# A change to a kernel

A Trainium2 kernel in Tile for eight cores. Each change is traced through the code before it is run; then its result is given, and at the end why.

## The reference

~~~python
import jax, jax.numpy as jnp
from jax import lax
import numpy as np
D_MODEL = 4096
BATCH = 1
SEQ = 256
DEPTH = 1
MEM_LEN = 256
HEAD_DIM = 128
DIL_GROUPS = ((128, 1), (512, 4), (2048, 16))
ATTN_WIDTH = 3 * D_MODEL // 8
CONV_WIDTH = 3 * D_MODEL // 8
XATTN_WIDTH = D_MODEL // 4
MIX_WIDTH = ATTN_WIDTH + CONV_WIDTH + XATTN_WIDTH
N_ATTN_HEADS = ATTN_WIDTH // HEAD_DIM
HEADS_PER_DIL = N_ATTN_HEADS // len(DIL_GROUPS)
N_XATTN_HEADS = 4
XATTN_HEAD_DIM = XATTN_WIDTH // N_XATTN_HEADS
CONV_K = 3
IN_COLS = 4 * ATTN_WIDTH + 4 * CONV_WIDTH + 2 * XATTN_WIDTH
BLOCK = 128
ROPE_THETA = 10000.0
EPS = 1e-6
NEG_INF = -1e30
kernel_name = "hybrid_dilated_conv_memory_layer"
def rms_norm(x, g):
    x32 = x.astype(jnp.float32)
    y = x32 * lax.rsqrt(jnp.mean(x32 * x32, axis=-1, keepdims=True) + EPS)
    return (y * g.astype(jnp.float32)).astype(x.dtype)
def rope(x, pos):
    half = x.shape[-1] // 2
    inv = 1.0 / (ROPE_THETA ** (jnp.arange(half, dtype=jnp.float32) / half))
    ang = pos.astype(jnp.float32)[:, None] * inv[None, :]
    cos = jnp.cos(ang)[:, None, :]
    sin = jnp.sin(ang)[:, None, :]
    x32 = x.astype(jnp.float32)
    x1, x2 = x32[..., :half], x32[..., half:]
    return jnp.concatenate([x1 * cos - x2 * sin, x2 * cos + x1 * sin], axis=-1).astype(x.dtype)
def dilated_window_attention(q, k, v, window, dilation):
    b, s, h, dh = q.shape
    steps = window // dilation
    L = s // dilation
    nb = -(-L // BLOCK)
    Lp = nb * BLOCK
    bd = b * dilation
    def to_sub(t):
        t = t.reshape(b, L, dilation, h, dh).transpose(0, 2, 1, 3, 4).reshape(bd, L, h, dh)
        return jnp.pad(t, ((0, 0), (0, Lp - L), (0, 0), (0, 0)))
    def band(t):
        tp = jnp.pad(t, ((0, 0), (BLOCK, 0), (0, 0), (0, 0))).reshape(bd, nb + 1, BLOCK, h, dh)
        return jnp.concatenate([tp[:, :-1], tp[:, 1:]], axis=2)
    qb = to_sub(q).reshape(bd, nb, BLOCK, h, dh)
    kb = band(to_sub(k))
    vb = band(to_sub(v))
    scores = jnp.einsum('znqhd,znkhd->znhqk', qb, kb,
                        preferred_element_type=jnp.float32) * (dh ** -0.5)
    qi = jnp.arange(BLOCK)[:, None]
    kk = jnp.arange(2 * BLOCK)[None, :]
    dist = qi + BLOCK - kk
    key_pos = (jnp.arange(nb)[:, None, None] - 1) * BLOCK + kk[None]
    valid = (dist >= 0) & (dist <= steps) & (key_pos >= 0)
    scores = jnp.where(valid[None, :, None], scores, NEG_INF)
    lse = jax.nn.logsumexp(scores, axis=-1)
    p = jnp.exp(scores - lse[..., None])
    out = jnp.einsum('znhqk,znkhd->znqhd', p.astype(v.dtype), vb)
    out = out.reshape(b, dilation, Lp, h, dh)[:, :, :L].transpose(0, 2, 1, 3, 4).reshape(b, s, h, dh)
    lse = lse.transpose(0, 1, 3, 2).reshape(b, dilation, Lp, h)[:, :, :L]
    lse = lse.transpose(0, 2, 1, 3).reshape(b, s, h)
    return out, lse
def short_conv(u, w):
    s = u.shape[1]
    up = jnp.pad(u, ((0, 0), (CONV_K - 1, 0), (0, 0)))
    y = up[:, 0:s] * w[0]
    for j in range(1, CONV_K):
        y = y + up[:, j:j + s] * w[j]
    return y
def memory_cross_attention(q, mk, mv):
    scores = jnp.einsum('bshd,bmhd->bhsm', q, mk,
                        preferred_element_type=jnp.float32) * (q.shape[-1] ** -0.5)
    p = jax.nn.softmax(scores, axis=-1)
    return jnp.einsum('bhsm,bmhd->bshd', p.astype(mv.dtype), mv)
def setup_float32(seed: int = 0) -> dict:
    key = jax.random.key(0)
    ks = jax.random.split(key, 10)
    f32 = jnp.float32
    x = jax.random.normal(ks[0], (BATCH, SEQ, D_MODEL), f32)
    mem = jax.random.normal(ks[1], (BATCH, MEM_LEN, D_MODEL), f32)
    pre_norm = 1.0 + 0.05 * jax.random.normal(ks[2], (DEPTH, D_MODEL), f32)
    w_in = jax.random.normal(ks[3], (DEPTH, D_MODEL, IN_COLS), f32) * D_MODEL ** -0.5
    conv_w = jax.random.normal(ks[4], (DEPTH, CONV_K, CONV_WIDTH), f32) * CONV_K ** -0.5
    mem_norm = 1.0 + 0.05 * jax.random.normal(ks[5], (DEPTH, D_MODEL), f32)
    w_mem_kv = jax.random.normal(ks[6], (DEPTH, D_MODEL, 2 * XATTN_WIDTH), f32) * D_MODEL ** -0.5
    w_out = jax.random.normal(ks[7], (DEPTH, MIX_WIDTH, D_MODEL), f32) * MIX_WIDTH ** -0.5
    post_norm = 1.0 + 0.05 * jax.random.normal(ks[8], (DEPTH, D_MODEL), f32)
    return {"x": x, "mem": mem, "pre_norm": pre_norm, "w_in": w_in, "conv_w": conv_w,
            "mem_norm": mem_norm, "w_mem_kv": w_mem_kv, "w_out": w_out,
            "post_norm": post_norm}
def reference_float32(x, mem, pre_norm, w_in, conv_w, mem_norm, w_mem_kv, w_out, post_norm):
    b, s, _ = x.shape
    m_len = mem.shape[1]
    pos = jnp.arange(s)
    mem_pos = jnp.arange(m_len)
    sizes = (ATTN_WIDTH,) * 4 + (CONV_WIDTH,) * 4 + (XATTN_WIDTH,) * 2
    split_pts = [int(c) for c in np.cumsum(sizes)[:-1]]
    for layer in range(DEPTH):
        h = rms_norm(x, pre_norm[layer])
        proj = h @ w_in[layer]
        q_a, k_a, v_a, z_a, u_c, b_c, c_c, z_c, q_x, z_x = jnp.split(proj, split_pts, axis=-1)
        q_a = rope(q_a.reshape(b, s, N_ATTN_HEADS, HEAD_DIM), pos)
        k_a = rope(k_a.reshape(b, s, N_ATTN_HEADS, HEAD_DIM), pos)
        v_a = v_a.reshape(b, s, N_ATTN_HEADS, HEAD_DIM)
        outs, lses = [], []
        for g, (window, dil) in enumerate(DIL_GROUPS):
            sl = slice(g * HEADS_PER_DIL, (g + 1) * HEADS_PER_DIL)
            o, l = dilated_window_attention(q_a[:, :, sl], k_a[:, :, sl], v_a[:, :, sl], window, dil)
            outs.append(o)
            lses.append(l)
        o = jnp.stack(outs, axis=2)
        alpha = jax.nn.softmax(jnp.stack(lses, axis=2), axis=2)
        y_attn = (o * alpha[..., None].astype(o.dtype)).reshape(b, s, ATTN_WIDTH)
        y_attn = y_attn * jax.nn.silu(z_a)
        y_conv = b_c * short_conv(c_c * u_c, conv_w[layer]) * jax.nn.silu(z_c)
        mkv = rms_norm(mem, mem_norm[layer]) @ w_mem_kv[layer]
        mk, mv = jnp.split(mkv, 2, axis=-1)
        mk = rope(mk.reshape(b, m_len, N_XATTN_HEADS, XATTN_HEAD_DIM), mem_pos)
        mv = mv.reshape(b, m_len, N_XATTN_HEADS, XATTN_HEAD_DIM)
        qx = rope(q_x.reshape(b, s, N_XATTN_HEADS, XATTN_HEAD_DIM), pos + m_len)
        y_x = memory_cross_attention(qx, mk, mv).reshape(b, s, XATTN_WIDTH) * jax.nn.silu(z_x)
        y = jnp.concatenate([y_attn, y_conv, y_x], axis=-1) @ w_out[layer]
        x = x + rms_norm(y, post_norm[layer])
    return x
_drawn_inputs = setup_float32
def setup_float32(seed=0):
    import zlib
    import numpy as np
    out = dict(_drawn_inputs(seed))
    spreads = {}
    factors = {'mem_norm': 8.0}
    for name, (base, spread) in spreads.items():
        noise = np.random.default_rng([zlib.crc32(name.encode()), seed]).standard_normal(out[name].shape)
        drawn = base * np.exp(spread * noise) if base else spread * noise
        out[name] = __import__('jax').numpy.asarray(drawn.astype(out[name].dtype))
    for name, factor in factors.items():
        out[name] = (out[name] * factor).astype(out[name].dtype)
    return out
def setup_inputs():
    return {k: jnp.asarray(v).astype(jnp.bfloat16) for k, v in setup_float32(0).items()}
def reference(**inputs):
    out = reference_float32(**{k: v.astype(jnp.float32) for k, v in inputs.items()})
    return jax.tree.map(lambda v: v.astype(jnp.bfloat16), out)
~~~

## The kernel

This version passes the check below. Parts that the changes do not touch are left out, as marked.

~~~python
from contextlib import ExitStack
import ml_dtypes
import numpy as np
import concourse.bass as bass
from concourse import mybir
from concourse.libnrt import (
    PhysicalAddress,
    get_dma_mask_from_physical,
    logical_to_physical_core_id,
# ... lines 10 to 15 stand in the diff
POOL = mybir.EngineType.Pool
EPS = 1e-6
D = 4096
S = 256
KT = 32
def input_shard_spec():
    chip = ("core_a", "core_b", "hbm")
    return {
        "w_out": (None, None, chip),
        "post_norm": (None, chip),
        "mem": (None, None, chip),
        "mem_norm": (None, chip),
    }
def _rope_tables():
    def cs(half, pos):
        inv = 1.0 / (10000.0 ** (np.arange(half, dtype=np.float64) / half))
        ang = inv[:, None] * np.asarray(pos, np.float64)[None, :]
        return np.cos(ang), np.sin(ang)
    pos = np.arange(S)
    c, s = cs(64, pos)
    ca = np.concatenate([c, c], 0)
    sa = np.concatenate([-s, s], 0)
    cx, sx = cs(128, pos + S)
    cm, sm = cs(128, pos)
    one, zero = np.ones((128, S)), np.zeros((128, S))
    per_m = [
        np.stack([ca, sa, cx, sx, one, zero]),
        np.stack([ca, sa, cx, sx, one, zero]),
# ... lines 44 to 50 stand in the diff
    for h in range(2):
        i = np.arange(128)[:, None] + 128 * h
        for g, dil in enumerate((1, 4, 16)):
            d = i - j
            ok = (d >= 0) & (d % dil == 0) & (d // dil <= 128)
            out[h, :, g, :] = np.where(ok, 0.0, -1e30)
    return out.reshape(2, 128, 3 * S)
def _arm_targets(arm):
    node = arm.node_id_4
    r = arm.logical % 8
    chip = arm.logical - r
    got = {}
    for q in range(4):
        ph = logical_to_physical_core_id(chip + r - r % 4 + q, node, trn_type="TRN2")
        got[q] = (
            PhysicalAddress.from_phys(ph),
            get_dma_mask_from_physical(int(arm) % 128, ph),
        )
    return r, got
def _split_engines(masks, counts):
    taken, got = 0, []
    for mask, n in zip(masks, counts):
        free = [e for e in range(16) if mask >> e & 1 and not taken >> e & 1][:n]
        assert len(free) == n, (masks, counts)
        m = sum(1 << e for e in free)
        taken |= m
        got.append(m)
    return got
def kernel(tc, ins, outs):
    nc = tc.nc
    x = ins["x"][0]
    mem = ins["mem"][0]
    w_in = ins["w_in"][0]
    w_mkv = ins["w_mem_kv"][0]
    w_out = ins["w_out"][0]
    conv_w = ins["conv_w"][0]
    pre = ins["pre_norm"]
    memn = ins["mem_norm"]
    post = ins["post_norm"]
    out = outs[0][0]
    groups = [list(range(8))]
    rope_d = nc.inline_tensor(_rope_tables(), name="rope_tabs")
    mask_d = nc.inline_tensor(_masks().astype(ml_dtypes.bfloat16), name="mask_tabs")
# ... lines 94 to 102 stand in the diff
        big = es.enter_context(tc.sbuf_pool(name="big", bufs=1))
        work = es.enter_context(tc.sbuf_pool(name="work", bufs=2))
        one = es.enter_context(tc.sbuf_pool(name="one", bufs=1))
        psum = es.enter_context(tc.psum_pool(name="ps", bufs=6))
        psum_t = es.enter_context(tc.psum_pool(name="pst", bufs=2))
        can1 = one.tile([128, 2816], BF, name="can1")
# ... lines 109 to 135 stand in the diff
        m_v = mem.rearrange("(t p) d -> p t d", p=128)
        wa = w_in[:, 0:6144].rearrange("(kt p) (m g s c) -> p kt m g s c", p=128, m=4, g=3, s=2)
        wx = w_in[:, 12288:14336].rearrange("(kt p) (q s b c) -> p kt q s b c", p=128, q=2, s=2, b=2)
        wm = w_mkv.rearrange("(kt p) (q s b c) -> p kt q s b c", p=128, q=2, s=2, b=2)
        wc = w_in[:, 6144:12288].rearrange("(kt p) (s c) -> p kt s c", p=128, s=4)
        wo = w_out.rearrange("(kt p) c -> p kt c", p=128)
# ... lines 142 to 147 stand in the diff
        for c in range(8):
# ... lines 149 to 155 stand in the diff
            for g in range(3):
                nc.sync.dma_start(
                    out=w[:, :, g * 256 : (g + 1) * 256],
                    in_=wa[:, ks, bass.ds(m_s, 1), g, bass.ds(s_s, 1), :].rearrange(
                        "p k o i d -> p k (o i d)"
                    ),
                )
            nc.sync.dma_start(
                out=w[:, :, 768:1024],
                in_=wx[
                    :, ks, bass.ds(mq_s, 1), bass.ds(s_s, 1), bass.ds(h_s, 1), :
# ... lines 167 to 177 stand in the diff
        w2 = []
        for c in range(2):
            w = wpool.tile([128, 16, 256], BF, name="w")
            nc.sync.dma_start(
                out=w[:],
                in_=wm[
                    :, 16 * c : 16 * c + 16, bass.ds(1 - mq_s, 1), bass.ds(s_s, 1),
                    bass.ds(h_s, 1), :,
                ].rearrange("p k o i b d -> p k (o i b d)"),
            )
            w2.append(w)
        w3 = []
# ... lines 190 to 206 stand in the diff
                nc.sync.dma_start(out=w[:], in_=wo[:, 0:8, :])
            elif c == 1:
                nc.sync.dma_start(out=w[:, 0:4], in_=wo[:, 8:12, :])
# ... lines 210 to 223 stand in the diff
            tp = psum_t.tile([128, 4, S], BF, name="tp")
            for k in range(4):
                for t in range(2):
                    col = c0 + k * 128
                    nc.tensor.transpose(
                        tp[:, k, t * 128 : (t + 1) * 128], src[:, t, col : col + 128], ident[:]
                    )
            nc.vector.tensor_tensor(
                out=dst, in0=tp[:], in1=g.unsqueeze(2).to_broadcast([128, 4, S]), op=ALU.mult
            )
        acc1 = [psum.tile([128, 2, S], F32, name="acc") for _ in range(4)]
        for c in range(8):
            transpose_in(xn, c * 512, xT[:, 4 * c : 4 * c + 4, :], gT[:, 4 * c : 4 * c + 4])
            for k in range(4):
                kk = 4 * c + k
                for u in range(8):
                    nc.tensor.matmul(
                        acc1[u // 2][:, u % 2, :],
                        lhsT=w1[c][:, k, u * 128 : (u + 1) * 128],
                        rhs=xT[:, kk, :],
                        start=(kk == 0 and u % 2 == 0),
# ... lines 245 to 251 stand in the diff
                )
                ms = one.tile([128, 2], F32, name="ms")
                for t in range(2):
                    junk = one.tile([128, 1024], BF, name="junk")
                    nc.scalar.activation(
                        junk[:, 0:512], mn[:, t, :], ACTF.Square, accum_out=ms[:, t : t + 1]
                    )
                nc.vector.tensor_copy(mmsg[:, 1024:1026], ms[:])
                nc.vector.tensor_tensor(
                    out=mmsg[:, 1026:1028], in0=ms[:], in1=mmsg[:, 1024:1026], op=ALU.subtract
                )
                inc = cc.remote_dma_broadcast_einops(
                    mTall[:], mmsg[:], remote_sem=cc.sems[0], repeat="R p s -> S p R s"
                )
                cc.wait_inc(cc.sems[0], inc, acquire=[mTall[:]])
        def rstd_bcast(ss, nm):
            v = one.tile([128, 2], F32, name=nm + "v")
            nc.vector.tensor_scalar(v[:], ss[:], 1.0 / D, EPS, op0=ALU.mult, op1=ALU.add)
            nc.scalar.activation(v[:], v[:], ACTF.Sqrt)
            r = one.tile([128, 2], F32, name=nm + "r")
            nc.vector.reciprocal(r[:], v[:])
            bps = psum_t.tile([128, S], F32, name="tp")
            for t in range(2):
                rb = one.tile([128, 128], F32, name="rb")
                nc.vector.tensor_copy(rb[:], r[:, t : t + 1].to_broadcast([128, 128]))
                nc.tensor.matmul(
                    bps[:, t * 128 : (t + 1) * 128], lhsT=rb[:], rhs=identf[:],
                    start=True, stop=True,
                )
            rbc = one.tile([128, S], F32, name=nm + "rbc")
            nc.vector.tensor_copy(rbc[:], bps[:])
            return rbc
        xsp = one.tile([128, 2, 4], F32, name="xsp")
        for c in range(4):
            for t in range(2):
                junk = one.tile([128, 1024], BF, name="junk")
                nc.scalar.activation(
                    junk[:], xn[:, t, c * 1024 : (c + 1) * 1024], ACTF.Square,
                    accum_out=xsp[:, t, c : c + 1],
                )
        xss = one.tile([128, 2], F32, name="xss")
# ... lines 293 to 301 stand in the diff
            return ap.rearrange("p (t s) -> p t s", t=2)
        def acc(u):
            return acc1[u // 2][:, u % 2, :]
        for u in range(6):
            g, a = divmod(u, 2)
            t1 = work.tile([128, S], F32, name="t1")
            t2 = work.tile([128, S], F32, name="t2")
            nc.vector.tensor_tensor(out=t1[:], in0=acc(u), in1=tab[:, 0, :], op=ALU.mult)
            nc.vector.tensor_tensor(
                out=t2[0:64, :], in0=acc(u)[64:128, :], in1=tab[0:64, 1, :], op=ALU.mult
            )
            nc.vector.tensor_tensor(
                out=t2[64:128, :], in0=acc(u)[0:64, :], in1=tab[64:128, 1, :], op=ALU.mult
            )
            nc.gpsimd.tensor_tensor(out=mR[:, a, :, g, :], in0=th(t1[:]), in1=th(t2[:]), op=ALU.add)
        def rope_pair(a0, a1, cos, sin, outs_):
            for o, (p, q, op) in enumerate(((a0, a1, ALU.subtract), (a1, a0, ALU.add))):
                t1 = work.tile([128, S], F32, name="t1")
                t2 = work.tile([128, S], F32, name="t2")
                nc.vector.tensor_tensor(out=t1[:], in0=p, in1=cos, op=ALU.mult)
                nc.vector.tensor_tensor(out=t2[:], in0=q, in1=sin, op=ALU.mult)
                nc.gpsimd.tensor_tensor(out=outs_[o], in0=th(t1[:]), in1=th(t2[:]), op=op)
        rope_pair(
            acc(6), acc(7), tab[:, 2, :], tab[:, 3, :], [mX[:, :, 0, :], mX[:, :, 1, :]]
        )
        def group_exchange(dst_tile, moves, recv):
            for arm in tc.SwitchCoreId([POOL], n=256):
                r, tgt = _arm_targets(arm)
                lst = moves(r % 4)
                ms = _split_engines([tgt[q][1] for q, *_ in lst], [n for *_, n in lst])
                cc.remote_dma_fused(
                    [
                        bass.RemoteDMATransfer(
                            dma_engine_mask=m,
                            srcs=[s_],
                            dsts=[
                                bass.Dst(
                                    d_, rid=tgt[q][0].rid, pnc=tgt[q][0].pnc, write_sem=recv.sem
                                )
                            ],
                            alu_op=bass.HOSTGEN_ALU_COPY,
                        )
                        for (q, d_, s_, _), m in zip(lst, ms)
                    ]
                )
            cc.wait_inc(recv, 16, acquire=[dst_tile[:]])
        cQ, cK, cV = can1[:, 0:384], can1[:, 384:1152], can1[:, 1152:1920]
        cZ, cQX, cZX = can1[:, 1920:2304], can1[:, 2304:2560], can1[:, 2560:2816]
        def f2(ap):
            return ap.rearrange("p a b -> p (a b)")
        def f3(ap):
            return ap.rearrange("p a b c -> p (a b c)")
        def moves1(m):
            lst = []
            for q in range(4):
                a, h = divmod(q, 2)
                if m in (1, 2):
                    lst.append((q, cK if m == 1 else cV, f3(mR[:, a]), 3))
                else:
                    lst.append((q, cQ if m == 0 else cZ, f2(mR[:, a, h]), 3))
            for h in range(2):
                lst.append((2 * (m % 2) + h, cQX if m < 2 else cZX, f2(mX[:, h]), 2))
            return lst
        group_exchange(can1, moves1, cc.sems[1])
        mss = one.tile([128, 2], F32, name="mss")
        nc.vector.tensor_reduce(
            mss[:],
            mTall[:, :, 1024:1028].rearrange("p r (a t) -> p t r a", t=2),
            axis=AX.XY,
            op=ALU.add,
# ... lines 372 to 378 stand in the diff
                nc.tensor.matmul(
                    acc2[:, u, :],
                    lhsT=w2[kk // 16][:, kk % 16, u * 128 : (u + 1) * 128],
                    rhs=mTall[:, kk // 4, (kk % 4) * S : (kk % 4 + 1) * S],
                    start=(kk == 0 and u == 0),
                    stop=(kk == KT - 1),
                    skip_group_check=True,
                )
        mM = one.tile([128, 2, 2, 128], BF, name="mM", tag="mn")
        rope_pair(
            acc2[:, 0, :], acc2[:, 1, :], tab[:, 4, :], tab[:, 5, :],
            [mM[:, :, 0, :], mM[:, :, 1, :]],
        )
        def moves2(m):
            d_ = f3(can2[:, 1 - m // 2])
            return [(2 * (m % 2) + h, d_, f3(mM[:]), 8) for h in range(2)]
        group_exchange(can2, moves2, cc.sems[2])
        yS = one.tile([128, 3, 128], BF, name="yS")
        yX = one.tile([128, 2, 128], BF, name="yX")
        q3 = cQ.rearrange("p (g s) -> p g s", g=3)
        k4 = cK.rearrange("p (t g s) -> p t g s", t=2, g=3)
        v4 = cV.rearrange("p (t g s) -> p t g s", t=2, g=3)
        sc = one.tile([128, 3, S], F32, name="sc")
        sps0 = psum.tile([128, 2, S], F32, name="acc")
        sps1 = psum.tile([128, 2, S], F32, name="acc")
        sps = [sps0[:, 0, :], sps0[:, 1, :], sps1[:, 0, :]]
        for g in range(3):
            for t in range(2):
                nc.tensor.matmul(
                    sps[g][:, t * 128 : (t + 1) * 128], lhsT=q3[:, g, :], rhs=k4[:, t, g, :],
                    start=True, stop=True, skip_group_check=True,
                )
        mask3 = mask[:].rearrange("p (g s) -> p g s", g=3)
        for g in range(3):
            nc.vector.scalar_tensor_tensor(
                out=sc[:, g, :], in0=sps[g], scalar=128.0**-0.5, in1=mask3[:, g, :],
                op0=ALU.mult, op1=ALU.add,
            )
        def softmax(sc_ap, n, scale, nm):
            nmx = one.tile([128, 1], F32, name=nm + "nmx")
            nc.vector.tensor_reduce(nmx[:], sc_ap, axis=AX.X, op=ALU.max, negate=True)
            if scale != 1.0:
                nc.vector.tensor_scalar(nmx[:], nmx[:], scale, None, op0=ALU.mult)
            p = one.tile([128, n], BF, name=nm + "p")
            ssum = one.tile([128, 1], F32, name=nm + "sum")
            nc.scalar.activation(
                p[:], sc_ap, ACTF.Exp, bias=nmx[:], scale=scale, accum_out=ssum[:]
            )
            rs = one.tile([128, 1], F32, name=nm + "rs")
            nc.vector.reciprocal(rs[:], ssum[:])
            dg = one.tile([128, 128], BF, name=nm + "dg")
            nc.vector.tensor_scalar(dg[:], ident[:], rs[:], None, op0=ALU.mult)
            return p, dg
        p, dg = softmax(sc[:].rearrange("p g s -> p (g s)"), 3 * S, 1.0, "a")
        vps = psum_t.tile([128, 6, 128], BF, name="tp")
        for t in range(2):
            for g in range(3):
                nc.tensor.transpose(vps[:, t * 3 + g, :], v4[:, t, g, :], ident[:])
        vt = one.tile([128, 6, 128], BF, name="vt")
        nc.vector.tensor_copy(vt[:], vps[:])
        pT = one.tile([128, 6, 128], BF, name="pT")
        for half in range(2):
            pps = psum.tile([128, 3, 128], F32, name="acc")
            for b in range(3):
                blk = half * 3 + b
                nc.tensor.matmul(
                    pps[:, b, :], lhsT=p[:, blk * 128 : (blk + 1) * 128], rhs=dg[:],
                    start=True, stop=True, skip_group_check=True,
# ... lines 447 to 449 left out
        for g in range(3):
            for t in range(2):
                nc.tensor.matmul(
                    ops[:, g, :], lhsT=vt[:, t * 3 + g, :], rhs=pT[:, g * 2 + t, :],
                    start=(t == 0), stop=(t == 1), skip_group_check=True,
                )
        zz = one.tile([128, 5, 128], F32, name="zz")
        zcat = can1[:, 1920:2304].rearrange("p (g s) -> p g s", g=3)
        nc.scalar.activation(zz[:, 0:3, :], zcat, ACTF.Tanh, scale=0.5)
        zxc = cZX.rearrange("p (g s) -> p g s", g=2)
        nc.scalar.activation(zz[:, 3:5, :], zxc, ACTF.Tanh, scale=0.5)
        nc.vector.scalar_tensor_tensor(
            out=zz[:, 0:3, :], in0=zz[:, 0:3, :], scalar=1.0, in1=zcat, op0=ALU.add, op1=ALU.mult
        )
        nc.vector.scalar_tensor_tensor(
            out=zz[:, 3:5, :], in0=zz[:, 3:5, :], scalar=1.0, in1=zxc, op0=ALU.add, op1=ALU.mult
        )
        nc.vector.scalar_tensor_tensor(
            out=yS[:], in0=ops[:], scalar=0.5, in1=zz[:, 0:3, :],
            op0=ALU.mult, op1=ALU.mult,
        )
        inc = cc.remote_dma_broadcast_einops(
            ySall[:], yS[:], remote_sem=cc.sems[3], repeat="R p j s -> S p R j s"
        )
        cc.wait_inc(cc.sems[3], inc, acquire=[ySall[:]])
        mk = can2[:, 0]
        mv = can2[:, 1]
        qx = cQX.rearrange("p (u s) -> p u s", u=2)
        xps = psum.tile([128, S], F32, name="acc")
        for t in range(2):
            for u in range(2):
                nc.tensor.matmul(
                    xps[:, t * 128 : (t + 1) * 128], lhsT=qx[:, u, :], rhs=mk[:, t, u, :],
                    start=(u == 0), stop=(u == 1), skip_group_check=True,
                )
        px, dgx = softmax(xps[:], S, 256.0**-0.5, "x")
        mvps = psum_t.tile([128, 4, 128], BF, name="tp")
        for t in range(2):
            for u in range(2):
                nc.tensor.transpose(mvps[:, t * 2 + u, :], mv[:, t, u, :], ident[:])
        mvt = one.tile([128, 4, 128], BF, name="mvt")
        nc.vector.tensor_copy(mvt[:], mvps[:])
        pxps = psum.tile([128, 2, 128], F32, name="acc")
        for t in range(2):
            nc.tensor.matmul(
                pxps[:, t, :], lhsT=px[:, t * 128 : (t + 1) * 128], rhs=dgx[:],
                start=True, stop=True, skip_group_check=True,
            )
        pxT = one.tile([128, 2, 128], BF, name="pxT")
        nc.scalar.copy(pxT[:], pxps[:])
        oxps = psum.tile([128, 2, 128], F32, name="acc")
        for u in range(2):
            for t in range(2):
                nc.tensor.matmul(
                    oxps[:, u, :], lhsT=mvt[:, t * 2 + u, :], rhs=pxT[:, t, :],
                    start=(t == 0), stop=(t == 1), skip_group_check=True,
                )
        nc.vector.scalar_tensor_tensor(
            out=yX[:], in0=oxps[:], scalar=0.5, in1=zz[:, 3:5, :],
            op0=ALU.mult, op1=ALU.mult,
        )
        inc = cc.remote_dma_broadcast_einops(
# ... lines 512 to 596 stand in the diff
        cc = ces.enter_context(
            tc.collective(replica_groups=groups, shared_outs=[finall[:]], sems=2)
# ... lines 599 to 618 stand in the diff
            nc.scalar.activation(sqj[:, 0:512], po[:], ACTF.Square, accum_out=pss[:])
            nc.vector.tensor_tensor(out=msg[:, 0:512], in0=po[:], in1=gpost[:], op=ALU.mult)
            nc.vector.tensor_copy(msg[:, 512:513], pss[:])
            nc.vector.tensor_tensor(
                out=msg[:, 513:514], in0=pss[:], in1=msg[:, 512:513], op=ALU.subtract
            )
            fin = finall[:, t]
            inc = cc.remote_dma_broadcast_einops(
                fin, msg[:], remote_sem=cc.sems[t], repeat="R p s -> S p R s"
            )
            cc.wait_inc(cc.sems[t], inc, acquire=[fin])
            parts = fin[:, :, 512:514]
            v = work.tile([128, 1], F32, name="fv")
            nc.vector.tensor_reduce(v[:], parts, axis=AX.XY, op=ALU.add)
            nc.vector.tensor_scalar(v[:], v[:], 1.0 / D, EPS, op0=ALU.mult, op1=ALU.add)
            nc.scalar.activation(v[:], v[:], ACTF.Sqrt)
            nc.vector.reciprocal(v[:], v[:])
            for hf in range(2):
                ot = wpool.tile([128, 4, 512], BF, name="w")
                nc.vector.scalar_tensor_tensor(
                    out=ot[:],
                    in0=fin[:, 4 * hf : 4 * hf + 4, 0:512],
                    scalar=v[:],
                    in1=xn[:, t, hf * 2048 : (hf + 1) * 2048].rearrange("p (r c) -> p r c", r=4),
                    op0=ALU.mult,
                    op1=ALU.add,
                )
                nc.sync.dma_start(
                    out=out[t * 128 : (t + 1) * 128, hf * 2048 : (hf + 1) * 2048],
                    in_=ot[:].rearrange("p r c -> p (r c)"),
                )
        ces.close()
~~~

## The check

Each version is built for the chip and then run in the instruction-level simulator with its race detector on. The run must end, and the outputs must be finite and agree with the reference within bounds. A version can fail by a data race, a semaphore race, a deadlock, NaN or inf, wrong values, a read of memory that it has not written, or a refusal by the build. The simulator fills memory that was never written with NaN and refuses most reads of bytes that still belong to an earlier tile. Tile gives a tile its slot at its first write; tiles of one tag take their slots in the order in which the code first writes them, while other ready work may be reordered; a deadlock over slots is found when the kernel is built.

## Change 1, to the kernel above

~~~diff
--- before.py
+++ after.py
@@ -10,6 +10,7 @@
 )
 BF = mybir.dt.bfloat16
 F32 = mybir.dt.float32
+F16 = mybir.dt.float16
 ALU = mybir.AluOpType
 ACTF = mybir.ActivationFunctionType
 AX = mybir.AxisListType
@@ -44,7 +45,7 @@
         np.stack([one, zero, one, zero, cm, sm]),
         np.stack([one, zero, one, zero, cm, sm]),
     ]
-    return np.stack(per_m).astype(np.float32)
+    return np.stack(per_m).astype(np.float16)
 def _masks():
     out = np.zeros((2, 128, 3, S), np.float32)
     j = np.arange(S)[None, :]
@@ -94,9 +95,14 @@
     ident_np = np.eye(128, dtype=np.float32)
     identf_d = nc.inline_tensor(ident_np, name="ident_f")
     ident_d = nc.inline_tensor(ident_np.astype(ml_dtypes.bfloat16), name="ident_b")
+    sel_np = np.zeros((2, 128, 2), np.float32)
+    sel_np[0, :, 0] = 1.0
+    sel_np[1, :, 0] = 0.5
+    sel_np[1, :, 1] = 0.5
+    sel_d = nc.inline_tensor(sel_np, name="sel_tab")
     def core_idx(eng):
         pid = eng.partition_id()
-        return pid, eng.snap(pid // 4), eng.snap(pid % 4), eng.snap(pid % 2)
+        return eng.snap(pid // 2), eng.snap(pid // 4), eng.snap(pid % 4), eng.snap(pid % 2)
     with ExitStack() as es:
         consts = es.enter_context(tc.sbuf_pool(name="consts", bufs=1))
         wpool = es.enter_context(tc.sbuf_pool(name="wts", bufs=10))
@@ -109,27 +115,29 @@
         can2 = one.tile([128, 2, 2, 2, 128], BF, name="can2")
         ySall = one.tile([128, 8, 3, 128], BF, name="ySall")
         yXall = one.tile([128, 8, 2, 128], BF, name="yXall")
-        yTall = one.tile([128, 8, S], BF, name="yTall")
-        yHall = one.tile([128, 8, S], BF, name="yHall")
+        can3 = one.tile([128, 2, 258], BF, name="can3")
+        can4 = one.tile([128, 258], BF, name="can4")
+        yTall = one.tile([128, 8, 2, 128], BF, name="yTall")
+        yHall = one.tile([128, 8, 128], BF, name="yHall")
         mTall = big.tile([128, 8, 1028], BF, name="mTall", tag="mT")
         ces = ExitStack()
         cc = ces.enter_context(
             tc.collective(
                 replica_groups=groups,
-                shared_outs=[t[:] for t in (can1, can2, ySall, yXall, yTall, yHall, mTall)],
-                sems=7,
-            )
-        )
-        pid_s, s_s, m_s, h_s = core_idx(nc.sync)
-        pid_a, s_a, m_a, h_a = core_idx(nc.scalar)
+                shared_outs=[t[:] for t in (can1, can2, can3, can4, ySall, yXall, yTall, yHall, mTall)],
+                sems=9,
+            )
+        )
+        gam = consts.tile([64, 128], BF, name="gam")
+        nc.vector.memset(gam[:], 0.0)
         ident = consts.tile([128, 128], BF, name="ident")
         nc.scalar.dma_start(out=ident[:], in_=ident_d[:, :])
-        gam = consts.tile([128, 128], BF, name="gam")
-        nc.vector.memset(gam[:], 0.0)
         nc.scalar.dma_start(out=gam[0:32, :], in_=pre[0].rearrange("(j p) -> j p", p=128))
         nc.scalar.dma_start(out=gam[32:36, :], in_=memn[0].rearrange("(j p) -> j p", p=128))
-        nc.scalar.dma_start(out=gam[64:67, :], in_=conv_w[:, bass.ds(pid_a * 192, 128)])
-        nc.scalar.dma_start(out=gam[96:99, 0:64], in_=conv_w[:, bass.ds(pid_a * 192 + 128, 64)])
+        j_s, s_s, m_s, h_s = core_idx(nc.sync)
+        j_a, s_a, m_a, h_a = core_idx(nc.scalar)
+        gcv = consts.tile([16, 128], BF, name="gcv")
+        nc.vector.memset(gcv[:], 0.0)
         xn = big.tile([128, 2, D], BF, name="xn")
         mn = one.tile([128, 2, 512], BF, name="mn", tag="mn")
         x_v = x.rearrange("(t p) d -> p t d", p=128)
@@ -142,6 +150,7 @@
         mq_s = nc.sync.snap(m_s // 2)
         identf = consts.tile([128, 128], F32, name="identf")
         tab = consts.tile([128, 6, S], F32, name="rope")
+        tab16 = consts.tile([128, 6, S], F16, name="rope16")
         mask = consts.tile([128, 3 * S], BF, name="mask")
         gpost = consts.tile([128, 512], BF, name="gpost")
         w1 = []
@@ -149,7 +158,7 @@
             nc.sync.dma_start(
                 out=xn[:, :, c * 512 : (c + 1) * 512], in_=x_v[:, :, c * 512 : (c + 1) * 512]
             )
-            if c == 1:
+            if c == 4:
                 nc.sync.dma_start(out=mn[:], in_=m_v)
             w = wpool.tile([128, 4, 1024], BF, name="w")
             ks = slice(4 * c, 4 * c + 4)
@@ -167,11 +176,11 @@
                 ].rearrange("p k o i b d -> p k (o i b d)"),
             )
             w1.append(w)
-            if c == 3:
-                nc.scalar.dma_start(out=identf[:], in_=identf_d[:, :])
-                nc.sync.dma_start(
-                    out=tab[:], in_=rope_d[bass.ds(m_s, 1)].rearrange("o t p s -> p (o t) s")
-                )
+            if c == 5:
+                nc.sync.dma_start(out=identf[:], in_=identf_d[:, :])
+        nc.sync.dma_start(
+            out=tab16[:], in_=rope_d[bass.ds(m_s, 1)].rearrange("o t p s -> p (o t) s")
+        )
         nc.sync.dma_start(
             out=mask[:], in_=mask_d[bass.ds(h_s, 1)].rearrange("o p s -> p (o s)")
         )
@@ -190,17 +199,25 @@
         k0 = 0
         while k0 < KT:
             n = min(5, KT - k0)
-            w = wpool.tile([128, n, 4, 192], BF, name="w")
-            for s in range(4):
+            w = wpool.tile([128, n, 2, 384], BF, name="w")
+            for q in range(2):
                 nc.sync.dma_start(
-                    out=w[:, :, s, :], in_=wc[:, k0 : k0 + n, s, bass.ds(pid_s * 192, 192)]
+                    out=w[:, :, q, :],
+                    in_=wc[
+                        :, k0 : k0 + n, bass.ds(2 * q + h_s, 1), bass.ds(j_s * 384, 384)
+                    ].rearrange("p k o c -> p k (o c)"),
                 )
             w3.append(w)
             k0 += n
+        for t in range(3):
+            nc.sync.dma_start(
+                out=gcv[5 * t : 5 * t + 3, :], in_=conv_w[:, bass.ds(j_s * 384 + t * 128, 128)]
+            )
+        sel = consts.tile([128, 2], F32, name="sel")
+        nc.sync.dma_start(out=sel[:], in_=sel_d[bass.ds(h_s, 1)].rearrange("o p s -> p (o s)"))
         nc.sync.dma_start(out=gpost[:], in_=post[0:1, :].partition_broadcast(128))
         w5 = []
-        cv = w_out[1536:3072].rearrange("(r q) c -> q r c", q=192)
-        ch = w_out[1536:3072].rearrange("(j e q) c -> e q j c", e=2, q=192)
+        cv = w_out[1536:3072].rearrange("(j t p) c -> p j t c", t=3, p=128)
         for c in range(4):
             w = wpool.tile([128, 8, 512], BF, name="w")
             if c == 0:
@@ -210,14 +227,14 @@
                 nc.sync.dma_start(out=w[:, 4:8], in_=wo[:, 24:28, :])
             elif c == 2:
                 nc.sync.dma_start(out=w[:, 0:4], in_=wo[:, 28:32, :])
-                nc.sync.dma_start(out=w[0:64, 4:8], in_=ch[0, 128:192])
-                nc.sync.dma_start(out=w[64:128, 4:8], in_=ch[1, 128:192])
+                nc.sync.dma_start(out=w[:, 4:8], in_=cv[:, :, 2, :])
             else:
-                nc.sync.dma_start(out=w[:], in_=cv[0:128])
+                for t in range(2):
+                    nc.sync.dma_start(out=w[:, 4 * t : 4 * t + 4], in_=cv[:, :, t, :])
             w5.append(w)
-        gps = psum_t.tile([128, 128], BF, name="tp")
-        nc.tensor.transpose(gps[:], gam[:], ident[:])
-        gT = consts.tile([128, 128], F32, name="gT")
+        gps = psum_t.tile([128, 64], BF, name="tp")
+        nc.tensor.transpose(gps[:], gam[:], ident[0:64, 0:64])
+        gT = consts.tile([128, 64], F32, name="gT")
         nc.vector.tensor_copy(gT[:], gps[:])
         xT = big.tile([128, KT, S], BF, name="xT")
         def transpose_in(src, c0, dst, g):
@@ -245,7 +262,7 @@
                         stop=(kk == KT - 1),
                         skip_group_check=True,
                     )
-            if c == 1:
+            if c == 6:
                 mmsg = one.tile([128, 1028], BF, name="mmsg")
                 transpose_in(
                     mn, 0, mmsg[:, 0:1024].rearrange("p (k s) -> p k s", k=4), gT[:, 32:36]
@@ -293,9 +310,7 @@
         nc.vector.tensor_reduce(xss[:], xsp[:], axis=AX.X, op=ALU.add)
         rx = rstd_bcast(xss, "x")
         for q in range(4):
-            nc.gpsimd.tensor_tensor(out=tab[:, q, :], in0=tab[:, q, :], in1=rx[:], op=ALU.mult)
-        r2 = one.tile([128, S], F32, name="r2")
-        nc.gpsimd.tensor_tensor(out=r2[:], in0=rx[:], in1=rx[:], op=ALU.mult)
+            nc.gpsimd.tensor_tensor(out=tab[:, q, :], in0=tab16[:, q, :], in1=rx[:], op=ALU.mult)
         mR = one.tile([128, 2, 2, 3, 128], BF, name="mR")
         mX = one.tile([128, 2, 2, 128], BF, name="mX")
         def th(ap):
@@ -372,7 +387,7 @@
         )
         rm = rstd_bcast(mss, "m")
         for q in range(4, 6):
-            nc.gpsimd.tensor_tensor(out=tab[:, q, :], in0=tab[:, q, :], in1=rm[:], op=ALU.mult)
+            nc.gpsimd.tensor_tensor(out=tab[:, q, :], in0=tab16[:, q, :], in1=rm[:], op=ALU.mult)
         acc2 = psum.tile([128, 2, S], F32, name="acc")
         for kk in range(KT):
             for u in range(2):
@@ -512,85 +527,92 @@
             yXall[:], yX[:], remote_sem=cc.sems[4], repeat="R p j s -> S p R j s"
         )
         cc.wait_inc(cc.sems[4], inc, acquire=[yXall[:]])
-        def conv3(src, ps, cwt, nm):
-            t_ = one.tile([128, S], F32, name="ccv")
-            tmp = t_[ps]
-            nc.vector.tensor_scalar(tmp, src[ps, 0:S], cwt[ps, 0:1], None, op0=ALU.mult)
-            for j in (1, 2):
-                nc.vector.scalar_tensor_tensor(
-                    out=tmp, in0=src[ps, j : j + S], scalar=cwt[ps, j : j + 1], in1=tmp,
-                    op0=ALU.mult, op1=ALU.add,
-                )
-            return tmp
-        def conv_out(u, b, c, z, ps, zps, cwt, y, nm):
-            zs = one.tile([128, S], F32, name="czs")
-            nc.vector.tensor_tensor(out=zs[zps, :], in0=z, in1=rx[zps, :], op=ALU.mult)
-            zt = one.tile([128, S], F32, name="czt")
-            nc.scalar.activation(zt[zps, :], zs[zps, :], ACTF.Tanh, scale=0.5)
-            zr = one.tile([128, S], F32, name="czr")
-            nc.gpsimd.tensor_tensor(out=zr[zps, :], in0=zs[zps, :], in1=rx[zps, :], op=ALU.mult)
-            us = one.tile([128, S], F32, name="cus")
-            nc.vector.tensor_tensor(out=us[ps, :], in0=u, in1=r2[ps, :], op=ALU.mult)
-            cu = one.tile([128, 2 + S], F32, name="ccu")
-            nc.gpsimd.memset(cu[:, 0:2], 0.0)
-            nc.vector.tensor_tensor(out=cu[ps, 2 : 2 + S], in0=c, in1=us[ps, :], op=ALU.mult)
-            bz = one.tile([128, S], F32, name="cbz")
-            nc.vector.scalar_tensor_tensor(
-                out=bz[ps, :], in0=zt[zps, :], scalar=1.0, in1=zr[zps, :],
-                op0=ALU.add, op1=ALU.mult,
-            )
-            nc.vector.tensor_tensor(out=bz[ps, :], in0=b, in1=bz[ps, :], op=ALU.mult)
-            cv_ = conv3(cu, ps, cwt, nm + "cv")
-            nc.vector.scalar_tensor_tensor(
-                out=y, in0=cv_, scalar=0.5, in1=bz[ps, :], op0=ALU.mult, op1=ALU.mult
-            )
-        wH = big.tile([128, KT, 4, 64], BF, name="wH", tag="mT")
-        for c, w in enumerate(w3):
-            n = min(5, KT - 5 * c)
-            nc.vector.tensor_copy(wH[:, 5 * c : 5 * c + n], w[:, :, :, 128:192])
-        lo, hi, full = slice(0, 64), slice(64, 128), slice(0, 128)
+        def conv_half(a0, a1, n, nm):
+            rb_ = rx[:].unsqueeze(1).to_broadcast([128, n, S])
+            bz = one.tile([128, n, S], F32, name="cbz")
+            nc.vector.tensor_tensor(out=bz[:], in0=a1, in1=rb_, op=ALU.mult)
+            tz = one.tile([128, n, S], F32, name="ctz")
+            nc.scalar.activation(tz[:], bz[:], ACTF.Tanh, scale=0.5)
+            nc.gpsimd.tensor_tensor(out=bz[:], in0=bz[:], in1=rb_, op=ALU.mult)
+            nc.vector.tensor_scalar(
+                tz[:], tz[:], sel[:, 1:2], sel[:, 0:1], op0=ALU.mult, op1=ALU.add
+            )
+            nc.vector.tensor_tensor(out=bz[:], in0=bz[:], in1=tz[:], op=ALU.mult)
+            pr = one.tile([128, n, 2 + S], BF, name=nm + "pr")
+            nc.vector.memset(pr[:, :, 0:2], 0.0)
+            nc.vector.tensor_tensor(out=pr[:, :, 2 : 2 + S], in0=a0, in1=bz[:], op=ALU.mult)
+            return pr
+        def conv_moves(pr, dst, n):
+            def moves(m):
+                h = m % 2
+                lst = []
+                for q in range(2):
+                    for t in range(n):
+                        lst.append(
+                            (m - h + q, dst[t][:, 0:130], pr[:, t, 128 * q : 128 * q + 130], 8 // n)
+                            if h == 0
+                            else (
+                                m - h + q, dst[t][:, 130:258],
+                                pr[:, t, 2 + 128 * q : 130 + 128 * q], 8 // n,
+                            )
+                        )
+                return lst
+            return moves
+        def conv_y(src, ts, y):
+            for src_, t, y_ in zip(src, ts, y):
+                cwt = gcT[:, 5 * t : 5 * t + 3]
+                tmp = work.tile([128, 128], F32, name="ccv")
+                nc.vector.tensor_scalar(tmp[:], src_[:, 0:128], cwt[:, 0:1], None, op0=ALU.mult)
+                for j in (1, 2):
+                    nc.vector.scalar_tensor_tensor(
+                        out=tmp[:], in0=src_[:, j : j + 128], scalar=cwt[:, j : j + 1], in1=tmp[:],
+                        op0=ALU.mult, op1=ALU.add,
+                    )
+                nc.vector.tensor_tensor(out=y_, in0=tmp[:], in1=src_[:, 130:258], op=ALU.mult)
+        gps = psum_t.tile([128, 16], BF, name="tp")
+        nc.tensor.transpose(gps[:], gcv[:], ident[0:16, 0:16])
+        gcT = consts.tile([128, 16], F32, name="gcT")
+        nc.vector.tensor_copy(gcT[:], gps[:])
         acc3 = [psum.tile([128, 2, S], F32, name="acc") for _ in range(2)]
         for kk in range(KT):
-            for u in range(4):
-                nc.tensor.matmul(
-                    acc3[u // 2][:, u % 2, :],
-                    lhsT=w3[kk // 5][:, kk % 5, u, 0:128],
-                    rhs=xT[:, kk, :],
-                    start=(kk == 0 and u % 2 == 0),
-                    stop=(kk == KT - 1),
-                    skip_group_check=True,
-                )
-        yT = one.tile([128, S], BF, name="yT")
-        conv_out(
-            acc3[0][:, 0, :], acc3[0][:, 1, :], acc3[1][:, 0, :], acc3[1][:, 1, :],
-            full, full, gT[:, 64:67], yT[:], "T",
-        )
+            for q in range(2):
+                for t in range(2):
+                    nc.tensor.matmul(
+                        acc3[q][:, t, :],
+                        lhsT=w3[kk // 5][:, kk % 5, q, t * 128 : (t + 1) * 128],
+                        rhs=xT[:, kk, :],
+                        start=(kk == 0 and t == 0),
+                        stop=(kk == KT - 1),
+                        skip_group_check=True,
+                    )
+        prT = conv_half(acc3[0][:], acc3[1][:], 2, "T")
+        dT = [can3[:, t] for t in range(2)]
+        group_exchange(can3, conv_moves(prT, dT, 2), cc.sems[7])
+        yT = one.tile([128, 2, 128], BF, name="yT")
+        conv_y(dT, (0, 1), [yT[:, t] for t in range(2)])
         inc = cc.remote_dma_broadcast_einops(
-            yTall[:], yT[:], remote_sem=cc.sems[5], repeat="R p s -> S p R s"
+            yTall[:], yT[:], remote_sem=cc.sems[5], repeat="R p t s -> S p R t s"
         )
         cc.wait_inc(cc.sems[5], inc, acquire=[yTall[:]])
         acc4 = psum.tile([128, 2, S], F32, name="acc")
         for kk in range(KT):
-            for u in range(2):
-                nc.tensor.matmul(
-                    acc4[:, u, :],
-                    lhsT=wH[:, kk, 2 * u : 2 * u + 2, :].rearrange("p s c -> p (s c)"),
+            for q in range(2):
+                nc.tensor.matmul(
+                    acc4[:, q, :],
+                    lhsT=w3[kk // 5][:, kk % 5, q, 256:384],
                     rhs=xT[:, kk, :],
-                    start=(kk == 0 and u == 0),
+                    start=(kk == 0 and q == 0),
                     stop=(kk == KT - 1),
                     skip_group_check=True,
                 )
-        yH = one.tile([128, S], BF, name="yH")
-        conv_out(
-            acc4[lo, 0, :], acc4[hi, 0, :], acc4[lo, 1, :], acc4[hi, 1, :],
-            lo, hi, gT[:, 96:99], yH[lo, :], "H",
-        )
+        prH = conv_half(acc4[:, 0:1, :], acc4[:, 1:2, :], 1, "H")
+        group_exchange(can4, conv_moves(prH, [can4[:]], 1), cc.sems[8])
+        yH = one.tile([128, 128], BF, name="yH")
+        conv_y([can4[:]], (2,), [yH[:]])
         inc = cc.remote_dma_broadcast_einops(
-            yHall[lo], yH[lo, :], remote_sem=cc.sems[6], repeat="R p s -> S p R s"
-        )
-        cc.wait_inc(cc.sems[6], inc, acquire=[yHall[lo]])
-        pairs = yHall[:].rearrange("p (j e) s -> p j e s", e=2)
-        nc.vector.tensor_copy(pairs[hi, :, 0, :], pairs[lo, :, 1, :])
+            yHall[:], yH[:], remote_sem=cc.sems[6], repeat="R p s -> S p R s"
+        )
+        cc.wait_inc(cc.sems[6], inc, acquire=[yHall[:]])
         ces.close()
         finall = big.tile([128, 2, 8, 514], BF, name="finall", tag="mT")
         ces = ExitStack()
@@ -599,20 +621,21 @@
         )
         for t in range(2):
             po = psum.tile([128, 512], F32, name="acc")
-            tk = slice(t * 128, (t + 1) * 128)
             order = []
             for kt in range(12):
                 order.append((kt // 8, kt % 8, ySall[:, 2 * (kt % 4) + t, kt // 4, :]))
             for kt in range(8):
                 order.append((1 + kt // 4, (4 + kt) % 8, yXall[:, 2 * (kt // 2) + t, kt % 2, :]))
-            for r in range(8):
-                order.append((3, r, yTall[:, r, tk]))
+            for u in range(2):
+                for j in range(4):
+                    order.append((3, 4 * u + j, yTall[:, 2 * j + t, u, :]))
             for j in range(4):
-                order.append((2, 4 + j, pairs[:, j, 0, tk]))
-            for n, (c, k, lhsT) in enumerate(order):
-                nc.tensor.matmul(
-                    po[:], lhsT=lhsT, rhs=w5[c][:, k, :], start=(n == 0), stop=(n == 31)
-                )
+                order.append((2, 4 + j, yHall[:, 2 * j + t, :]))
+            with tc.manual_schedule(engines={mybir.EngineType.PE}):
+                for n, (c, k, lhsT) in enumerate(order):
+                    nc.tensor.matmul(
+                        po[:], lhsT=lhsT, rhs=w5[c][:, k, :], start=(n == 0), stop=(n == 31)
+                    )
             msg = work.tile([128, 514], BF, name="msg")
             sqj = one.tile([128, 1024], BF, name="junk")
             pss = work.tile([128, 1], F32, name="pss")
~~~

### Trace

1. Hunks in order.
- `F16` is added and `_rope_tables` returns float16.
- `sel_d` [2,128,2] is added. `core_idx` returns `pid // 2` first.
- New shared tiles are `can3` [128,2,258] and `can4` [128,258]; `yTall` and `yHall` are reshaped; `sems=9`.
- `gam` shrinks to 64 rows and `gcv` [16,128] appears.
- `tab16` is loaded in place of `tab`. The `mn` load moves to c==4, `identf` to c==5 on sync, and the `mmsg` block to c==6.
- w3 becomes [128,n,2,384]. Loads for `gcv` and `sel` are added. Conv rows of w5 are regrouped.
- `r2`, `wH`, `conv3` and `conv_out` go. `conv_half`, `conv_moves`, `conv_y` and two exchanges on sems 7 and 8 come.
- The final `order` changes and runs in `tc.manual_schedule` for PE.

2. Rope tables. Does any read of `tab` precede its write now that its DMA is gone? `for q in range(4)` writes tab[:,0..3] from `tab16` and `rx` before `acc(u)` reads planes 0 to 3. `for q in range(4, 6)` writes planes 4 and 5 before the `acc2` rope. All six planes are covered, and `tab16` is filled whole by its DMA, float16 to float16, so no cast arises on the sync queue. GpSimd reads only SBUF. Values lie in [-1,1], so float16 costs about 2^-11 relative, finer than bf16. Closed.

3. `gam`. Rows 0:32 and 32:36 are loaded and the memset covers the rest. The transpose takes [64,128] with a 64x64 identity into [128,64] bf16, matching its input dtype and of even length. Remaining readers use columns up to 36; the old readers of 64:67 and 96:99 are deleted. Closed.

4. `gcv`. Loads land on rows 0-2, 5-7 and 10-12 over a full memset. The transpose gives [128,16]; `gcT[:, 5*t : 5*t+3]` picks 0-2, 5-7 and 10-12. Source columns are j*384 + t*128; the last is 1152+256+128 = 1536, in bounds.

5. w3. Stream `2*q + h_s`: h=0 takes 0 and 2 (u, c); h=1 takes 1 and 3 (b, z). Columns j*384..+384 end at 1536 for j=3. A tile is 5*768*2 = 7680 bytes under the 8192 slot; the last trip has k0=30, n=2.

6. Slots of `wpool`, 10. w1 and w2 take all 10; w3 takes 7 released ones, w5[0..2] the other 3, and w5[3] needs w3[0] back. Does something that releases w3[0] wait for a DMA behind w5[3] on sync? w3[0] is last read by the `acc4` loop, kk=0..4. That needs `xT`, w3 and a PSUM slot. `gcv` and `sel`, needed by the conv work, are issued before w5. Output stores alone come later. No cycle.

7. PSUM groups. For `acc3[q]`, `start` is true at kk=0, t=0 in each bank; t=1 then meets clear bits and overwrites, as the Trainium skill's PSUM page states for a group sharing a zero region. `acc4` starts once, at q=0, and q=1 overwrites. After that every kk adds. acc3 takes two of six banks and acc4 one. Closed.

8. `conv_half` by value. h=0: `sel` = (1,0), tz = 1, bz = c·rx², pr = u·c·rx². The two rx factors match two normalised streams. h=1: `sel` = (0.5,0.5), tz = 0.5·tanh(z·rx/2)+0.5 = sigmoid; bz = z·rx²·sigmoid; pr = b·rx·silu(z·rx). Correct, and the former 0.5 is inside `sel`. Each vector instruction has at most one PSUM tensor. GpSimd multiplies SBUF by SBUF. Both pointer scalars are F32. The ScalarE read of `bz` and GpSimd's in-place write touch a tracked tile, so that overwrite is ordered. `pr` columns 0:2 are zeroed and 2:258 written.

9. Exchange geometry. The h=0 core sends `pr[:, t, 128*q : 128*q+130]`: q=0 gives 0:130 with zero halo, q=1 gives 128:258. The h=1 core sends 2:130 and 130:258. Destinations 0:130 and 130:258 are disjoint and fill 258 columns. In `conv_y`, tap j reads j:j+128, which is position s+j-2, as `short_conv` requires; the multiplier is at 130:258. Receiver h holds sequence half h.

10. Does the receive count reach exactly 16? In `moves1`, a core gets four transfers of 3 and two of 2, which is 16, so increments follow engine counts. can3: two senders, two t, 8//2 = 4 each: 16. can4: two senders of 8: 16. `cc.sems[7]` and `[8]` are each used once, and 0 to 8 is nine. No shared meeting.

11. Could `_split_engines` assert? Each core now asks 4+4 to q=0 and then 4+4 to q=1 of its pair. Greedy picks in mask order make that the same as 8 and 8. `moves2` asks 8 and 8 of the own pair for m=0 and m=3. For m=1 and m=2 the own-pair masks are not printed, but `moves1` draws 16 engines over all four targets there. No line shows a narrower mask; a small doubt remains.

12. Could a peer write can3 early, or could `pr` be overwritten while being sent? can3 and can4 are in `shared_outs`, have tags of their own, and no local instruction writes them. `Tpr` and `Hpr` are separate tags used once. `cbz` and `ctz` are reused by the second call, but only local instructions read them. The send precedes the wait in the program on every core, so no wait cycle appears.

13. Output pairing. w5[3] index 4t+j holds rows 1536 + j*384 + t*128. `order` uses (3, 4u+j) with `yTall[:, 2*j+t, u, :]`: core 2j+t is pair j, sequence half t, channel tile u. w5[2] index 4+j holds tile 2 and meets `yHall[:, 2*j+t, :]`. The count is 12+8+8+4 = 32, so stop at n=31. The broadcasts "R p t s -> S p R t s" and "R p s -> S p R s" fit [128,8,2,128] and [128,8,128]. `manual_schedule` holds PE to code order, and each operand is produced earlier without needing `po`.

14. SBUF space, padded to 32 bytes per partition.
- `wts` 81920 and `big` 16448+16384+16384 = 49216.
- `consts`: 768 (three 256s) + 512 + 6144 + 3072 + 1536 + 1024 + 32 + 256 + 64 = 13408.
- `work`: 2*(1024+1024+512+1056+32+32) = 7360.
- `one`: shared tiles 25664; `mn`, `mmsg`, `ms`, `junk` 6208; statistics 2752; `mR` to `sc` 8480; attention 8384; conv 8000. Total 59488.
The sum is 211392. The Trainium skill's SBUF page gives about 208 KiB usable, 212992, so about 1600 bytes remain. It fits, narrowly.

15. `finall` takes tag mT after `mTall`; with `wH` gone there is one tenant fewer, and its own collective opens after `ces.close()`. The moved `mn` load (c==4) precedes its reader at c==6, and `mM` takes that slot later.

16. Weighing: no fault was found. The riskiest new access is the peer write into can3, read by `conv_y`. It is closed by `cc.wait_inc(recv, 16, acquire=[dst_tile[:]])` with 4·4 = 16 increments and disjoint columns. Residual doubts are engine masks and the narrow SBUF margin. The forecast is a pass.

Verdict before the run: it passes the check (chance of passing: 82 in 100).

### Result

The version passed the check.

## Why change 1 passed

A near version produced NaN or inf:

~~~text
concourse.bass_interp.WorkerFailure: Worker process crashed during simulation: 4 (exit code 1), 5 (exit code 1), 6 (exit code 1)
Worker 4 raised bass_rust.NonfiniteError: tp_1392 has 896 nan elements, 43.75%
(The other workers' errors are in this exception's `raised`, and on stderr.)
~~~

From that version to this one:

~~~diff
--- before.py
+++ after.py
@@ -137,4 +137,6 @@
         j_s, s_s, m_s, h_s = core_idx(nc.sync)
         j_a, s_a, m_a, h_a = core_idx(nc.scalar)
+        gcv = consts.tile([16, 128], BF, name="gcv")
+        nc.vector.memset(gcv[:], 0.0)
         xn = big.tile([128, 2, D], BF, name="xn")
         mn = one.tile([128, 2, 512], BF, name="mn", tag="mn")
@@ -150,5 +152,4 @@
         tab = consts.tile([128, 6, S], F32, name="rope")
         tab16 = consts.tile([128, 6, S], F16, name="rope16")
-        gcv = consts.tile([16, 128], BF, name="gcv")
         mask = consts.tile([128, 3 * S], BF, name="mask")
         gpost = consts.tile([128, 512], BF, name="gpost")
~~~

The easy place to break is `gcv`, a [16, 128] tile that the conv loads fill only in part. `gcv[5 * t : 5 * t + 3, :]` writes rows 0-2, 5-7 and 10-12. Rows 3, 4, 8, 9, 13, 14 and 15 get no load, yet `nc.tensor.transpose(gps[:], gcv[:], ident[0:16, 0:16])` reads all sixteen. `nc.vector.memset(gcv[:], 0.0)` gives those seven rows a value.

The near version lacks that memset. Its message counts 896 NaN elements, 43.75%, in `tp_1392`. Seven rows of 128 are 896, and the [128, 16] result has 2048 elements; 896/2048 is 43.75%. The name fits `gps`, whose tag is "tp".

The deciding rule is in the check's text: the simulator fills never-written memory with NaN. The read of `gps` by `nc.vector.tensor_copy(gcT[:], gps[:])` counts whole, although `gcT[:, 5 * t : 5 * t + 3]` later takes only the nine filled columns.

The exact count shows that the NaN stayed in the seven columns and did not spread. If a chip's transpose behaves likewise, stale rows would reach no output (not run).

The trace in hindsight. The forecast was right. Step 4 decided the point that the near version exposes: rows 0-2, 5-7 and 10-12 "over a full memset". Step 16 named the can3 write as the riskiest access instead; that closure is sound, since two senders with two transfers of 4 give 16.

Step 14 has false parts: "attention 8384" leaves out `mvt` (1024) and `pxT` (512), so attention is 9920, and "conv 8000" is 6464. The total 59488 and the sum 211392 stand, with about 1,400 bytes left.

Step 11 rested on unprinted engine masks, and step 13's ordering claim on unprinted `manual_schedule` behaviour. The pass settles, for this build and simulator, the masks and the SBUF fit.

To carry over. When a small packed tile is loaded with gaps and then transposed whole, and the result is read whole, check that every row of the operand is written first, even rows whose columns are not used after that read; the simulator flags NaN from unwritten rows.
